# A change to a kernel

A Trainium2 kernel in raw Bass. Each change is traced through the code before it is run; then its result is given, and at the end why.

## The inputs

From the reference program:

~~~python
D_MODEL = 2048
BATCH = 1
SEQ = 256
DEPTH = 2
GRID_W = 64
CTX_LEN = 256
N_EVEN = (DEPTH + 1) // 2
N_ODD = DEPTH // 2
POOL_WINDOWS = (2, 4, 8, 16)
N_POOL = 4
POOL_W = D_MODEL // 2
POOL_GROUP = POOL_W // N_POOL
RWKV_W = D_MODEL // 2
RWKV_HEAD = 64
RWKV_HEADS = RWKV_W // RWKV_HEAD
LORA_W = 64
GN_EPS = 64e-5
ATT_HEADS = 16
HEAD_DIM = D_MODEL // ATT_HEADS
KV_HEADS = 4
GROUP = ATT_HEADS // KV_HEADS
ATT_W = ATT_HEADS * HEAD_DIM
KV_W = KV_HEADS * HEAD_DIM
AXIS_DIM = HEAD_DIM // 2
ROPE_THETA = 10000.0
Q_BLOCK = 128
EV_GATE_W = POOL_W + RWKV_W
EV_IN = POOL_W + 3 * RWKV_W + 4 * LORA_W + EV_GATE_W
EV_SPLITS = (POOL_W, POOL_W + RWKV_W, POOL_W + 2 * RWKV_W, POOL_W + 3 * RWKV_W,
             POOL_W + 3 * RWKV_W + 2 * LORA_W, POOL_W + 3 * RWKV_W + 4 * LORA_W)
OD_IN = ATT_W + 2 * KV_W + ATT_W
DEEPNORM_ALPHA = (2 * DEPTH) ** 0.25
DEEPNORM_BETA = (8 * DEPTH) ** -0.25
DEPTH_2 = 1
N_MEM = 256
D_MIX = D_MODEL
GROUP_W = D_MIX // 4
GLA_HEADS = 4
def setup_inputs(seed=0):
    out = dict(first_inputs(seed))
    for name, value in second_inputs(seed + 1).items():
        if name != "x":
            out[name + "_2"] = value
    return out
def setup_inputs(seed=0):
    import zlib
    import numpy as np
    out = dict(_drawn_inputs(seed))
    spreads = {}
    factors = {'c_ctx': 2.729,
     'mod_b': 8.0,
     'pool_scale': 8.0,
     'rw_mu_lora': 4.712,
     'rw_w2': 8.0,
     'rw_a0': 8.0,
     'rw_k_k': 8.0,
     'rw_k_a': 7.379,
     'rw_gn_g': 8.0,
     'rw_gn_b': 8.0,
     'q_norm_g': 8.0,
     'k_norm_g': 8.0,
     'gla_gk_b_2': 5.535,
     'gla_norm_g_2': 8.0,
     'hy_ffn_b1_2': 8.0,
     'hy_ffn_b2_2': 7.44,
     'hy_sin_freq_2': 8.0,
     'grp_norm_g_2': 4.238,
     'mem_norm_g_2': 8.0,
     'final_norm_g_2': 2.741}
    for name, (base, spread) in spreads.items():
        noise = np.random.default_rng([zlib.crc32(name.encode()), seed]).standard_normal(out[name].shape)
        drawn = base * np.exp(spread * noise) if base else spread * noise
        out[name] = __import__('jax').numpy.asarray(drawn.astype(out[name].dtype))
    for name, factor in factors.items():
        out[name] = (out[name] * factor).astype(out[name].dtype)
    return out
~~~

## The kernel

This version passes the check below. Parts that the changes do not touch are left out, as marked.

~~~python
from contextlib import ExitStack
import numpy as np
import concourse.bass as bass
from concourse import mybir
F32 = mybir.dt.float32
F32R = mybir.dt.float32r
ALU = mybir.AluOpType
ACT = mybir.ActivationFunctionType
AXX = mybir.AxisListType.X
P = 128
D = 2048
KT = D // P
T = 256
SEQ2 = 2 * T
HPS = 8
# ... lines 16 to 23 stand in the diff
ALPHA = 4.0 ** 0.25
C1 = -0.5 * float(np.exp(-0.5))
# ... lines 26 to 30 left out
EV_R, EV_K, EV_V, EV_WD, EV_AD, EV_G = 1024, 2048, 3072, 4096, 4224, 4352
# ... lines 32 to 34 left out
def _pack(parts):
    at, cols, off = {}, [], 0
    for name, a in parts:
        a = np.asarray(a, np.float64)
        full = np.zeros((P, a.shape[1]))
        full[: a.shape[0]] = a
        at[name] = (off, a.shape[1])
# ... lines 42 to 70 left out
        lo, hi = np.clip(t - w // 2, 0, T), np.clip(t - w // 2 + w, 0, T)
# ... lines 72 to 106 left out
    tt = pos / np.float32(T)
# ... lines 108 to 120 left out
VECS = [
# ... lines 122 to 130 left out
for _n, _, _w in VECS:
# ... lines 132 to 138 left out
    cols = [np.asarray(x[key], np.float32).reshape(-1, P).T for _, key, _ in VECS]
# ... lines 140 to 148 left out
MUL, ADD, SUB, POW = ALU.mult, ALU.add, ALU.subtract, ALU.pow
LAT, CTX = 0, 1
SHIFT, SCALE, GATE = 0, 1, 2
ENGINES = ("dve", "act", "pool", "pe")
class Turn:
    def __init__(self, items):
        self.items, self.n = items, 0
    def next(self):
        self.n += 1
        return self.items[(self.n - 1) % len(self.items)]
class Space:
    def __init__(self, ap, base, end):
        self.ap, self.at, self.end = ap, base, end
    def take(self, n):
        a, self.at = self.at, self.at + n
        assert self.at <= self.end, (self.at, self.end)
        return self.ap[:, a:a + n]
class Table:
    def __init__(self):
        self.named, self.counts, self.sems = {}, {}, {}
    def again(self, sems):
        self.counts, self.sems = {}, sems
    def at(self, *name):
        return self.named.get(name) or self.unknown(name)
# ... lines 173 to 176 left out
    def then_inc(self, sem, n):
        return self
class Eng:
    def __init__(self, e, table, sem):
        self.e, self.table, self.sem, self.had, self.tail = e, table, sem, {}, None
    def on(self, sem):
        self.sem = sem
    def n(self, *names, sem=None, by=1):
        s = sem or self.sem
        c = self.table.counts[s] = self.table.counts.get(s, 0) + by
        for name in names:
            self.table.named[name] = (s, c)
        if sem is None:
            self.tail = (s, c)
        return self.table.sems.get(s), by
    def here(self, *name):
        self.table.named[name] = self.tail
    def last(self):
        return self.tail
    def wait_ge(self, sem, count):
        if self.e is not None and self.had.get(sem, 0) < count:
            self.had[sem] = count
            self.e.wait_ge(self.table.sems[sem], count)
    def tt(self, o, a, b, op):
        return Nothing() if self.e is None else self.e.tensor_tensor(o, a, b, op)
    def ts(self, o, a, s1, s2, op0, op1=None):
        if self.e is None:
            return Nothing()
        return self.e.tensor_scalar(o, a, s1, None, op0) if op1 is None else self.e.tensor_scalar(o, a, s1, s2, op0, op1)
    def stt(self, o, a, s, b, op0, op1):
        return Nothing() if self.e is None else self.e.scalar_tensor_tensor(o, a, s, b, op0, op1)
# ... lines 208 to 223 left out
    def act(self, o, a, f, scale=1.0, bias=0.0, accum=None):
        if self.e is None:
            return Nothing()
        if accum is not None:
            return self.e.activation(o, a, f, bias=bias, scale=scale, accum_out=accum)
        return self.e.activation(o, a, f, bias=bias, scale=scale)
    def mm(self, o, l, r, start, stop):
        return Nothing() if self.e is None else self.e.matmul(o, l, r, start=start, stop=stop)
    def tr(self, o, a, ident):
        return Nothing() if self.e is None else self.e.transpose(o, a, ident)
    def dma(self, o, a):
        return Nothing() if self.e is None else self.e.dma_start(o, a)
class Piece:
    def __init__(self, slot, use, base, m, n, after):
        self.slot, self.use, self.base, self.m, self.n, self.after = slot, use, base, m, n, after
        self.name = (slot, use)
class Group:
    def __init__(self, act_, kt, tiles, w, c0, n, kind, args, done, is_feats, rot):
# ... lines 242 to 247 stand in the diff
        self.piece = None
        self.part, self.part_use = number % 3, number // 3
# ... lines 250 to 255 left out
def w_src(w, k0, nk, c0, n):
    return w.rearrange("(k p) n -> p k n", p=P)[:, k0:k0 + nk, c0:c0 + n]
# ... lines 258 to 261 left out
class Lane:
    def __init__(self, take):
        t = take
        self.r, self.v, self.kp, self.t1 = (t(256) for _ in range(4))
        self.AR = t(512).rearrange("p (c a t) -> p c a t", c=2, a=2)
        self.B, self.K = t(256), t(256)
        fd = t(512)
        self.BDf, self.KDf = fd[:, 0:256], fd[:, 256:512]
        self.Vt = t(256).rearrange("p (c h n) -> p c h n", c=2, h=2)
        self.S = [t(64), t(64)]
        self.dc = t(16)
        o = t(3584)
        q = lambda a: o[:, a:a + 256]
        self.rs, self.sq, self.k, self.lw, self.bc, self.ag, self.kk, self.bb = (q(256 * i) for i in range(8))
        self.BE = o[:, 2048:2560]
        self.E = o[:, 2560:3328]
        self.E3 = [self.E[:, 256 * i:256 * i + 256] for i in range(3)]
        self.E2D = q(3328)
        hc = lambda ap: ap.rearrange("p (h c a n) -> p h c a n", h=2, c=2, a=2)
        self.LR, self.KR = hc(o[:, 0:512]), hc(o[:, 512:1024])
        self.X = o[:, 1024:1536].rearrange("p (c h n) -> p c h n", c=2, h=2)
        self.Xf = o[:, 1024:1536]
        self.BKD = o[:, 1536:2048]
        self.BD = o[:, 1536:1792].rearrange("p (c h n) -> p c h n", c=2, h=2)
        self.KD = o[:, 1792:2048].rearrange("p (c h n) -> p c h n", c=2, h=2)
        self.Z = [o[:, a:a + 768].rearrange("p (c h x n) -> p c h x n", c=2, h=2, x=3) for a in (2048, 2816)]
        self.G, self.DI, self.Q = q(2048), q(2304), q(2560)
        self.y, self.yc, self.ysq = q(2816), q(3072), q(3328)
class Pair:
    def __init__(self, name, x, hi, k, R):
        self.name = name
        self.x = x.rearrange("p (k t) -> p k t", k=k)
        t = self.x.shape[2]
        four = lambda ap: [R(ap[:, i * t:(i + 4) * t]).rearrange("p (k t) -> p k t", k=4) for i in range(0, k, 4)]
        lo4, hi4 = four(x), four(hi)
        self.lo = [lo4[i // 4][:, i % 4, :] for i in range(k)]
        self.hi = [hi4[i // 4][:, i % 4, :] for i in range(k)]
    def cols(self, k, tl=None):
        c = slice(0, self.x.shape[2]) if tl is None else slice(tl * P, tl * P + P)
        return self.hi[k][:, c], self.lo[k][:, c]
class Mixed(Pair):
    def __init__(self, name, lo, hi, R):
        self.name, self.x = name, lo
        self.lo, self.hi = [R(a) for a in lo], [R(a) for a in hi]
    def cols(self, k, tl=None):
        c = slice(tl * P, tl * P + P)
        return self.hi[k][:, c], self.lo[k][:, c]
def layout(nc, ctx, I, out):
    M = Memory()
    M.I, M.out = I, out
    def sb(name, n):
        return ctx.enter_context(nc.sbuf_tensor(name, [P, n], F32))
# ... lines 314 to 317 left out
    M.bank = [ctx.enter_context(nc.psum_tensor(f"bank{i}", [P, 512], F32))[:] for i in range(2)]
    lanes = [ctx.enter_context(nc.psum_tensor(f"lane{i}", [P, 1536], F32))[:] for i in range(2)]
    M.bank += [a[:, 512 * i:512 * i + 512] for a in lanes for i in range(3)]
    M.pair = [a[:, 0:1024].rearrange("p (b n) -> p b n", b=2) for a in lanes]
    M.cm = sb("cm", cm_np.shape[1])[:]
    M.vec = sb("vec", NVEC)[:]
    M.vx = sb("vx", 16)[:]
    M.smod = sb("smod", KT * 32)[:]
    M.smv = M.smod.rearrange("p (k s) -> p k s", s=32)
    M.mrows = sb("mrows", 512)[:]
    M.modv = sb("modv", 192)[:]
    M.small = sb("small", 64)[:]
    M.st2 = sb("st2", 64)[:]
    M.ring = sb("ring", RING * PIECE)[:]
# ... lines 332 to 336 left out
    def R(ap):
# ... lines 338 to 341 left out
    at = lambda o, n: arena[:, o:o + n]
    XR = free_words - 3 * PIECE
# ... lines 344 to 346 left out
    M.R, M.at = R, at
# ... lines 348 to 350 left out
    M.C = C
    M.ident, M.nh = C("ident"), C("neghalf")
    M.SI = [M.cm[:, cm_at[f"sc{d}"][0]:cm_at[f"sc{d}"][0] + 128] for d in range(2)]
    M.vcol = lambda name, i: M.vec[:, VEC_AT[name][0] + i:VEC_AT[name][0] + i + 1]
    M.v0 = lambda n, w: M.vec[:, VEC_AT[n][0]:VEC_AT[n][0] + w]
    M.w0h, M.a0h, M.omka, M.ps_h = M.small[:, 0:16], M.small[:, 16:32], M.small[:, 32:40], M.small[:, 48:56]
    M.mv = [M.modv[:, 96 * l:96 * l + 96].rearrange("p (f s) -> p f s", s=2) for l in range(2)]
    M.mb = [M.vec[:, VEC_AT["mod_b"][0] + 48 * l:VEC_AT["mod_b"][0] + 48 * l + 48] for l in range(2)]
    def modcol(l, part, ft, side):
        i = 96 * l + (part * 16 + ft) * 2 + side
# ... lines 361 to 369 stand in the diff
    seg2 = lambda ap: ap.rearrange("p (s t) -> p s t", s=2)
    M.wd_p, M.ad_p = seg2(lraw[:, 0:516]), seg2(lraw[:, 516:1032])
    M.rkv = [[seg2(sp.take(516)) for _ in range(3)] for _ in range(2)]
    M.sg = [sp.take(512) for _ in range(2)]
    M.o_d = [lraw[:, 0:512], lraw[:, 512:1024]]
# ... lines 375 to 380 stand in the diff
    M.x_tm = sp.take(4 * D).rearrange("p (t n) -> p t n", t=4)
    mark_pool = sp.at
    M.cpool = sp.take(cp_np.shape[1])
    M.cnt = [M.cpool[:, cp_at[f"cnt{g}"][0]:cp_at[f"cnt{g}"][0] + T].unsqueeze(1).to_broadcast([P, 2, T]) for g in range(4)]
    M.poolw = sp.take(2048).rearrange("p (g k n) -> p g k n", g=4, k=2)
    M.mix = Mixed("mix", [at(mark_mix + k * SEQ2, SEQ2) if k < 8 else at(KT * SEQ2 + (k - 8) * SEQ2, SEQ2) for k in range(KT)],
                  [at(k * SEQ2, SEQ2) for k in range(KT)], R)
    PADW = 272
    M.pads = [sp.take(2 * PADW) for _ in range(8)]
    M.apad = [seg2(a) for a in M.pads]
    M.sums = [[seg2(sp.take(2 * PADW)) for _ in range(2)] for _ in range(2)]
    M.sgp = at(0, 8 * 512).rearrange("p (f t) -> p f t", f=8)
    assert sp.at + 2048 <= XR
    M.pooled = [[seg2(sp.take(512)) for _ in range(2)] for _ in range(2)]
    sp = Space(arena, mark_pool, XR)
    M.gbc = [sp.take(D) for _ in range(2)]
    M.lng, M.lnb = sp.take(D), sp.take(D)
    M.dtmp = sp.take(512)
    lnst = sp.take(128)
    M.lnq = [lnst[:, 32 * tl:32 * tl + 32] for tl in range(4)]
    M.h1l = Pair("h1l", at(0, 4096), at(4096, 4096), KT, R)
    M.h1c = Pair("h1c", at(8192, 4096), at(12288, 4096), KT, R)
    M.xk = M.x_tm[:, 2:4, :]
    sp = Space(arena, XK + 2 * D, XR)
    M.ksb = sp.take(4 * 512).rearrange("p (t n) -> p t n", t=4)
    M.vsb = sp.take(4 * 512).rearrange("p (t n) -> p t n", t=4)
    M.kT = sp.take(4 * 512).rearrange("p (h t) -> p h t", h=4)
    qsb_ = sp.take(2 * D)
    M.qsb = qsb_.rearrange("p (t n) -> p t n", t=2)
    M.rtmp = [sp.take(512) for _ in range(3)]
    M.crope = sp.take(cr_np.shape[1])
    M.rope = lambda nm, tl, x: M.crope[:, cr_at[nm][0] + tl * 64 + 32 * x:cr_at[nm][0] + tl * 64 + 32 * x + 32] \
        .unsqueeze(1).to_broadcast([P, 4, 32])
    M.qg, M.kg = sp.take(P), sp.take(P)
    M.st1 = sp.take(64)
    M.gtmp = [sp.take(T) for _ in range(2)]
    M.gF = Pair("gF", at(8192, 4096), qsb_, KT, R)
    M.qT = at(12288, 4096).rearrange("p (h t) -> p h t", h=16)
    M.pS = [at(16384 + 512 * i, 512) for i in range(4)]
    M.pT = [at(16384 + 2048 + 1024 * i, 1024).rearrange("p (k q) -> p k q", k=4) for i in range(2)]
    M.gb1 = at(XK + 2 * D, D)
    M.lng1, M.lnb1 = at(XK + 3 * D, D), at(XK + 4 * D, D)
    M.hF = Pair("hF", at(0, 4096), at(4096, 4096), KT, R)
    rtm_ = at(RT, 4096)
    M.rtm = rtm_.rearrange("p (t n) -> p t n", t=2)
    sp = Space(arena, M3, XR)
# ... lines 427 to 430 left out
    M.X_ = X_
    M.xcol = lambda name, tl: cx[:, cx_at[name][0] + tl:cx_at[name][0] + tl + 1]
    mark3 = sp.at
    M.mF = Pair("mF", at(MF, 4096), at(GAP, 4096), KT, R)
    gp = Space(arena, GAP, GAP + 4096)
    M.qk = gp.take(4 * T).rearrange("p (f t) -> p f t", f=4)
    M.vg = gp.take(2 * 1024).rearrange("p (t n) -> p t n", t=2)
    M.oacc = gp.take(2 * 512).rearrange("p (t n) -> p t n", t=2)
    M.lr = [sp.take(T) for _ in range(2)]
    M.gkw = [sp.take(T) for _ in range(2)]
    M.lrr = sp.take(64).rearrange("p (t n) -> p t n", t=2)
    M.glg = sp.take(P)
    M.gk, M.gab, M.gbc_ = sp.take(T), sp.take(T), sp.take(T)
    M.gx = sp.take(4 * T)
    M.gx4 = [M.gx[:, T * i:T * i + T] for i in range(4)]
    M.sts = M.gx.rearrange("p (c n) -> p c n", c=8)
    M.qe, M.kd = sp.take(T), sp.take(T)
    M.scm = sp.take(512).rearrange("p (x t) -> p x t", x=4)
    M.gdc = sp.take(8)
    M.uf = sp.take(4 * T).rearrange("p (g t) -> p g t", g=4)
    M.zq_, M.kz_, M.kdz_ = sp.take(2 * T), sp.take(2 * T), sp.take(512)
    M.zq = M.zq_.rearrange("p (h t) -> p h t", h=2)
    M.kz = M.kz_.rearrange("p (h t) -> p h t", h=2)
# ... lines 454 to 516 left out
def order_of_work():
    order = []
    def step(*s):
        order.append(s)
    fillings = [0] * NBANK
    def bank(turn):
        b = turn.next()
        fillings[b] += 1
# ... lines 525 to 541 stand in the diff
    def drain(gen):
        for _ in gen:
            pass
    def weave(main, fill, n=1):
        done = 0.0
        for w in main:
            done += n * (1 if w is None else w)
# ... lines 549 to 590 stand in the diff
        pair = lambda: [bank(p) for p in pair_turns[d]]
        step("shift", d, n, bank(t))
        yield WT[0]
        step("decay", d, n)
        yield WT[1]
# ... lines 596 to 618 left out
        by, bs = bank(t), pair()
# ... lines 620 to 629 left out
        yield WT[10]
        b = bank(t)
        step("gn_sum", d, n, b)
        yield WT[2]
        step("gn_root", d, n, b)
        yield WT[2]
# ... lines 636 to 686 stand in the diff
        return Group(act_, kt, [0, 1, 2, 3], w, c0, 512, kind, args, done, True, 0)
    chores = []
    def finish_chores():
        while chores:
            drain(chores.pop(0))
    def stream(groups, turn):
# ... lines 693 to 702 left out
        def prepare(u):
            g = u.group
            if u.half == 0:
                k0, m2 = u.whole
# ... lines 707 to 709 left out
        def products(u):
            g = u.group
            if u.k == 0:
                g.banks = [bank(turn) for _ in g.tiles]
            step("times_w", u)
            if u.k + u.m == g.kt:
                for b, f in zip(g.banks, g.tiles):
                    step(g.kind, b, f, *g.args)
                if g.done:
                    g.done()
# ... lines 720 to 980 left out
def sync_program(sp, M, order):
    I = M.I
    def fence(name):
        for e in ENGINES:
            sp.wait_ge(*sp.table.at("fence", name, e))
    def load(name, o, a):
        sp.dma(o, a).then_inc(*sp.n((name,), sem=f"ld_{name}", by=16))
    def start():
        load("cm", M.cm, I["k_main"])
        load("vec", M.vec, I["k_vec"])
    def load_piece(pc, w, l, k0, c0):
        if pc.after:
            sp.wait_ge(*sp.table.at(*pc.after))
        src = I[w][l] if l is not None else I[w]
# ... lines 995 to 1002 stand in the diff
                sp.wait_ge(*sp.table.at("rkv_free", hp - 2, e))
        for j, nm in enumerate(("rw_w2", "rw_a2")):
            sp.dma(M.lora[hp % 2][:, j, :], I[nm][:, hp * P:hp * P + P]) \
                .then_inc(*sp.n(("lora", hp), sem=f"ld_lora{hp % 2}", by=16))
    def load_pool():
        fence("first")
        sp.wait_ge(*sp.table.at("pads0"))
        for f in range(8):
            sp.wait_ge(*sp.table.at("spilled", 2 * f))
# ... lines 1012 to 1017 left out
    def pool_done():
# ... lines 1019 to 1021 left out
    def load_ln0():
# ... lines 1023 to 1025 left out
    def rope_load():
# ... lines 1027 to 1053 left out
    def load_fg():
        sp.wait_ge(*sp.table.at("gate_up_read"))
        load("fg", M.fg, row(I["final_norm_g_2"]))
    def finish(tl):
        for h in range(2):
            sp.wait_ge(*sp.table.at("result", tl, h))
            c = slice(1024 * h, 1024 * h + 1024)
# ... lines 1061 to 1067 stand in the diff
            take[s[0]](*s[1:])
def tensor_program(pe, M, order):
    at, C, ident = pe.table.at, M.C, M.ident
    def fresh(b):
        if b[1]:
            pe.wait_ge(*at("free", b[0], b[1] - 1))
# ... lines 1074 to 1077 left out
    def ring(pc):
        return M.ring[:, pc.base:pc.base + pc.m * pc.n].rearrange("p (k n) -> p k n", k=pc.m)
# ... lines 1080 to 1088 left out
    def mod(l, g, pc, k0, b):
# ... lines 1090 to 1098 left out
        i.then_inc(*pe.n(("emptied", *pc.name), ("full", *b)))
    def mod_col(l, g, b):
        fresh(b)
        pe.wait_ge(*at("cm"))
        pe.wait_ge(*at("mod_row", l, g))
# ... lines 1104 to 1120 stand in the diff
            for e in ("dve", "act", "pool"):
                pe.wait_ge(*at("unit_end", d, n - 1, e))
        fresh(b)
        r, cols = slice(64 * d, 64 * d + 64), slice(seg * T, seg * T + T)
# ... lines 1125 to 1129 left out
        pe.mm(bk[:, 256:512], M.lora[hp % 2][r, 1, :], M.ta[r, cols], True, True).then_inc(*pe.n(("full", *b)))
# ... lines 1131 to 1136 left out
    def kk_sum(d, n, b):
# ... lines 1138 to 1143 left out
    def keys(d, n, b):
# ... lines 1145 to 1148 left out
    def turn_AV(d, n, b):
        s = M.lane[d]
        turn4(b, [s.AR[:, 0, 0, :], s.AR[:, 1, 0, :], s.v[:, 0:P], s.v[:, P:2 * P]], ("v", d, n), ("A", d, n))
    def P_LR(d, n, bp):
# ... lines 1153 to 1270 left out
    def state(d, n, i, by, bs):
        s, seg = M.lane[d], n % 2
# ... lines 1273 to 1288 left out
    def centre(d, n, by, b):
# ... lines 1290 to 1298 left out
    def read_out(d, n, b):
        pe.wait_ge(*at("gn_rs", d, n))
        spread(M.lane[d], b)
        pe.here("unit_end", d, n, "pe")
# ... lines 1303 to 1309 stand in the diff
        pe.on("pe_rest")
    def times_w(u):
        g = u.group
        hi, lo = (a[:, 0:u.m * g.n].rearrange("p (k n) -> p k n", k=u.m) for a in M.parts[u.part])
# ... lines 1314 to 1316 left out
        pe.wait_ge(*at("w", u.number))
        end = u.k + u.m == g.kt
# ... lines 1319 to 1542 left out
    def ff_go():
        pe.here("ff", "pe")
# ... lines 1545 to 1551 stand in the diff
        to_mix, fn_channels, fn_tokens, sc_sum, sc_out, x3_done, hy_one, hy_two, hy_taps, hy_filter, hy_rows, hy_there,
        hy_back, kv_done, x_scores, x_turned, x_values, ff_go, load_fg, fence)}
# ... lines 1554 to 1556 left out
def vector_program(v, M, order):
# ... lines 1558 to 1566 left out
    def own():
        v.wait_ge(*v.last())
    def start():
        v.on("dve_even")
        v.zero(M.smod).then_inc(*v.n())
        for i, cv in enumerate(("c", "c_ctx")):
            v.wait_ge(*at("mod_tanh", i))
            v.ts(M.vx, M.vx, 0.5, 0.5, MUL, ADD).then_inc(*v.n())
# ... lines 1575 to 1577 left out
        v.ts(M.w0h, M.v0("w0", 16), 0.5, None, MUL).then_inc(*v.n())
        v.ts(M.a0h, M.v0("a0", 16), 0.5, None, MUL).then_inc(*v.n())
# ... lines 1580 to 1599 stand in the diff
            v.wait_ge(*at("lora_in", j))
            dv = dst.rearrange("p (s t) -> p s t", s=2)
            for d in range(2):
# ... lines 1603 to 1606 left out
                v.tt(dv[r], nb, u, SUB).then_inc(*v.n())
                own()
                v.stt(dv[r], dv[r], M.vec[r, m0:m0 + 1], u, MUL, ADD).then_inc(*v.n(("shifted", j), ("ta",)))
    def gate_in(hp, b):
# ... lines 1611 to 1613 left out
    def shift(d, n, b):
        hp, seg = divmod(n, 2)
# ... lines 1616 to 1624 left out
    def decay(d, n):
# ... lines 1626 to 1723 left out
    def state(d, n, i, by, bs):
        s, seg = M.lane[d], n % 2
# ... lines 1726 to 1738 left out
    def centre(d, n, by, b):
# ... lines 1740 to 1748 left out
    def read_out(d, n, b):
# ... lines 1750 to 1753 left out
        v.ts(s.yc, s.yc, M.vcol("gn_g", d * 8 + hp), M.vcol("gn_b", d * 8 + hp), MUL, ADD).then_inc(*v.n())
        own()
        v.tt(M.o_d[d][:, seg * T:seg * T + T], s.yc, s.t1, ADD).then_inc(*v.n(("o", d, n)))
        v.here("unit_end", d, n, "dve")
    def combine(hp):
        for d in range(2):
# ... lines 1760 to 1766 stand in the diff
        fence("first")
# ... lines 1768 to 1770 left out
        v.ts(M.ps_h, M.v0("pool_scale", 8), 0.5, None, MUL).then_inc(*v.n(("ps_h",)))
    def split_w(u):
        hi, lo = (a[:, 0:u.m * u.group.n].rearrange("p (k n) -> p k n", k=u.m) for a in M.parts[u.part])
        pc = u.piece
# ... lines 1775 to 1777 left out
    def split(name, k):
        p = M.pairs[name]
        v.wait_ge(*at("hi", name, k))
        v.tt(p.lo[k], p.x[:, k, :] if name != "mix" else p.x[k], p.hi[k], SUB).then_inc(*v.n((name, k)))
# ... lines 1782 to 2259 left out
    def finish(tl):
# ... lines 2261 to 2268 left out
        for h in range(2):
# ... lines 2270 to 2276 stand in the diff
        gl_scores, gl_states, gl_out, gl_norm, us_in, uf_in, local_ready, fn_channels, fn_tokens, sc_conv, sc_root, sc_out,
# ... lines 2278 to 2282 left out
def scalar_program(a, M, order):
# ... lines 2284 to 2290 left out
    def own():
        a.wait_ge(*a.last())
    def copied(b, dst, *names, scale=1.0):
        full(b)
        a.act(dst, M.bank[b[0]][:, 0:dst.shape[-1]], ACT.Copy, scale=scale).then_inc(*a.n(("free", *b), *names))
    def start():
        a.on("act_even")
        a.wait_ge(*at("vec"))
        for i, cv in enumerate(("c", "c_ctx")):
            if i:
                a.wait_ge(*at("mod_s", 0))
# ... lines 2302 to 2316 stand in the diff
        full(b)
        a.wait_ge(*at("zero_lora"))
        a.act((M.wd_p, M.ad_p)[j][:, :, 1:257], seg2(M.bank[b[0]]), ACT.Copy).then_inc(*a.n(("free", *b), ("lora_in", j)))
    def lora_shift():
        a.wait_ge(*at("shifted", 0))
        a.act(M.tw, M.tw, ACT.Tanh).then_inc(*a.n(("tw",)))
    def rkv_in(hp, i, b):
# ... lines 2324 to 2328 left out
        a.act(M.rkv[hp % 2][i][:, :, 1:257], seg2(M.bank[b[0]]), ACT.Copy).then_inc(*a.n(("free", *b), ("rkv", hp, i)))
# ... lines 2330 to 2336 stand in the diff
        if n:
# ... lines 2338 to 2341 left out
        a.act(s.lw, M.bank[b[0]][:, 0:256], ACT.Tanh, scale=0.5, bias=M.w0h[:, w:w + 1]).then_inc(*a.n(("lw", d, n)))
        a.act(s.ag, M.bank[b[0]][:, 256:512], ACT.Tanh, scale=0.5, bias=M.a0h[:, w:w + 1]) \
            .then_inc(*a.n(("free", *b), ("ag_in", d, n)))
    def decay(d, n):
# ... lines 2346 to 2352 left out
    def turn_AV(d, n, b):
# ... lines 2354 to 2358 left out
    def double(d, n, i, bp):
# ... lines 2360 to 2364 left out
    def KV(d, n, b):
# ... lines 2366 to 2369 left out
    def turn_BK(d, n, b):
# ... lines 2371 to 2373 left out
    def centre(d, n, by, b):
# ... lines 2375 to 2379 left out
    def read_out(d, n, b):
# ... lines 2381 to 2383 left out
    def spill_out(i, b):
# ... lines 2385 to 2395 left out
    def split_w(u):
        hi = M.parts[u.part][0][:, 0:u.m * u.group.n].rearrange("p (k n) -> p k n", k=u.m)
        pc = u.piece
        src = M.ring[:, pc.base:pc.base + pc.m * pc.n].rearrange("p (k n) -> p k n", k=pc.m)[:, u.half:u.half + u.m, :]
        a.wait_ge(*at("loaded", *pc.name))
        if u.number >= 3:
            a.wait_ge(*at("used", u.number - 3))
        a.act(hi, src, ACT.Copy).then_inc(*a.n(("w_hi", u.number)))
    def split(name, k, *waits):
        p = M.pairs[name]
        for w in waits:
# ... lines 2407 to 2413 stand in the diff
    def pool_done():
# ... lines 2415 to 2427 left out
    def rope_load():
# ... lines 2429 to 2431 left out
    def h1(name, ft, b):
        p, side = M.pairs[name], LAT if name == "h1l" else CTX
# ... lines 2434 to 2436 left out
        a.act(p.x[:, ft, :], M.bank[b[0]][:, 0:T], ACT.Identity, scale=M.modcol(1, SCALE, ft, side),
              bias=M.modcol(1, SHIFT, ft, side)).then_inc(*a.n(("h1_even", name, ft)))
# ... lines 2439 to 2688 left out
    def ff_gate(b, f, n):
# ... lines 2690 to 2695 left out
        a.act(M.ftmp[f % 2], M.bank[b[0]][:, 0:T], ACT.Tanh, scale=0.5).then_inc(*a.n(("ff_tanh", c)))
    def ff_up(b, f, n):
# ... lines 2698 to 2704 stand in the diff
        fn_channels, fn_tokens, uh_in, add_x, hy_one, hy_two, hy_taps, hy_sides, hy_filter, hy_rows, hy_there, hy_norm,
        mem_done, kf_in, vr_in, kv_done, xq_in, xq_done, x_scores, x_turned, x_values, ff_go, ff_gate, ff_up, fence)}
    take["split"] = split_step
# ... lines 2708 to 2710 left out
def pool_program(g, M, order):
# ... lines 2712 to 2727 left out
    def shift(d, n, b):
        hp, seg = divmod(n, 2)
# ... lines 2730 to 2890 left out
def program(nc, I, out):
    with ExitStack() as ctx:
# ... lines 2893 to 2899 left out
        table.again({s: ctx.enter_context(nc.semaphore(f"s_{s}")) for s in table.counts})
# ... lines 2901 to 2942 left out
~~~

## The check

Each version is built for the chip and then run in the instruction-level simulator with its race detector on. The run must end, and the outputs must be finite and agree with the reference within bounds. A version can fail by a data race, a semaphore race, a deadlock, NaN or inf, wrong values, a read of memory that it has not written, or a refusal by the build. The simulator fills memory that was never written with NaN and refuses most reads of bytes that still belong to an earlier tile.

## Change 1, to the kernel above

~~~diff
--- before.py
+++ after.py
@@ -16,8 +16,8 @@
 NBANK = 8
 RING = 3
 LAG = 1
-WT = (2, 3, 1, 2, 1, 1, 0, 1, 1, 1, 1, 1)
-BIG = (2, 3)
+WT = (1.5, 2.5, 1.5, 2.5, 0.5, 0.5, 0, 0.75, 0.5, 0.5, 1, 1)
+MOD_SHARE = 0.1
 CHORES = (3, 1)
 ATT = (1.3, 1.0, 0.3)
 PIECE = 2048
@@ -242,6 +242,13 @@
         self.act, self.kt, self.tiles, self.w, self.c0, self.n = act_, kt, tiles, w, c0, n
         self.kind, self.args, self.done, self.feats, self.rot = kind, args, done, is_feats, rot
         self.banks = None
+class Sum:
+    def __init__(self, c0, kind, *args):
+        self.c0, self.kind, self.args, self.bank = c0, kind, args, None
+class Blocks:
+    def __init__(self, number, piece, off, last, blocks):
+        self.number, self.piece, self.off, self.last, self.blocks = number, piece, off, last, blocks
+        self.part = number % 3
 class Unit:
     def __init__(self, group, k, m, half, last_half, number):
         self.group, self.k, self.m, self.half, self.last_half, self.number = group, k, m, half, last_half, number
@@ -361,9 +368,10 @@
         return M.modv[:, i:i + 1]
     M.modcol = modcol
     sp = Space(arena, 0, free_words)
-    M.hT = sp.take(KT * SEQ2).rearrange("p (k t) -> p k t", k=KT)
-    M.mix_r = sp.take(8 * SEQ2).rearrange("p (k t) -> p k t", k=8)
-    mark_mix = sp.at
+    M.h0 = Pair("h0", sp.take(KT * SEQ2), sp.take(KT * SEQ2), KT, R)
+    M.hT = M.h0.x
+    mark_mix = KT * SEQ2 + 8 * SEQ2
+    M.mix_r = at(KT * SEQ2, 8 * SEQ2).rearrange("p (k t) -> p k t", k=8)
     M.lora = [sp.take(256).rearrange("p (j n) -> p j n", j=2) for _ in range(2)]
     lraw = sp.take(2 * 516)
     M.tw, M.ta = sp.take(512), sp.take(512)
@@ -375,6 +383,8 @@
     M.lane = [Lane(sp.take), Lane(sp.take)]
     M.stage = [sp.take(512) for _ in range(2)]
     M.spill = nc.dram_tensor("spill", [16, P, 512], F32, kind="Internal").ap()
+    M.spill_mix = nc.dram_tensor("spill_mix", [8, P, 512], F32, kind="Internal").ap()
+    assert sp.at <= XR, (sp.at, XR)
     M.parts = [(R(at(XR + i * PIECE, PIECE // 2)), R(at(XR + i * PIECE + PIECE // 2, PIECE // 2))) for i in range(3)]
     sp.at = mark_mix
     M.mix_p = sp.take(8 * SEQ2).rearrange("p (k t) -> p k t", k=8)
@@ -525,17 +535,16 @@
         return b, fillings[b] - 1
     slot_turn = Turn(list(range(RING)))
     slot_use = {}
-    slot_base = {0: 0, 1: PIECE, 2: 2 * PIECE, "h0": (RING - 1) * PIECE, "h1": (RING - 1) * PIECE + PIECE // 2}
-    half_turn = Turn(["h0", "h1"])
-    after_switch = {}
-    def piece(w, l, k0, m, c0, n, half=False):
-        s = half_turn.next() if half else slot_turn.next()
+    def stretch(turn, m, n):
+        s = turn.next()
         u = slot_use[s] = slot_use.get(s, -1) + 1
-        pc = Piece(s, u, slot_base[s], m, n, after_switch.pop(s, None) or (("emptied", s, u - 1) if u else None))
+        return Piece(s, u, s * PIECE, m, n, ("emptied", s, u - 1) if u else None)
+    def piece(w, l, k0, m, c0, n, turn=slot_turn):
+        pc = stretch(turn, m, n)
         step("load_piece", pc, w, l, k0, c0)
         return pc
     turn_all = Turn(list(range(8)))
-    big_turn, side_turn = Turn([0]), Turn([1])
+    ev_turn, mod_turn = Turn([0]), Turn([1])
     pair_turns = [[Turn([2]), Turn([3])], [Turn([5]), Turn([6])]]
     unit_turns = [Turn([4]), Turn([7])]
     st_turn, aux = Turn([0, 1, 2, 3, 4]), Turn([5, 6, 7])
@@ -549,42 +558,60 @@
             while done >= 1:
                 done -= 1
                 next(fill, None)
-    def modulation(l, turn, first, last, half=False):
-        for g in range(first, last):
-            b = bank(turn)
-            nk = 2 if half else 4
-            for k0 in range(0, KT, nk):
-                pc = piece("mod_w", l, k0, nk, g * 512, 512, half)
-                step("mod", l, g, pc, k0, b)
-                yield 1
-            step("mod_row", l, g, b)
-            yield 1
-            step("mod_col", l, g, bank(turn))
-    def product(k0, c0, turn, half, evac, *args):
-        b = bank(turn)
-        nk = PIECE // P // (2 if half else 1)
-        for k in range(0, KT, nk):
-            pc = piece("ev_w_in", None, k, nk, c0, P, half)
-            for j in range(nk):
-                step("ev_in", pc, j, k + j, b)
-                if k + j == KT - 1:
-                    step(evac, *args, b)
-                yield 1
+    numbers = [0]
+    def blocks(pc, off, last, bl):
+        numbers[0] += 1
+        u = Blocks(numbers[0] - 1, pc, off, last, bl)
+        step("ev_split", u)
+        return u
+    def ev_blocks(u, turn):
+        for j, (sm, k) in enumerate(u.blocks):
+            if k == 0:
+                sm.bank = bank(turn)
+            step("ev_times", u, j)
+            if k == KT - 1:
+                step(sm.kind, *sm.args, sm.bank)
+                if sm.kind == "lora_in" and sm.args[0] == 1:
+                    step("lora_shift")
+            yield k == KT - 1
+    def loaded(turn, k0, m, sums):
+        pc = stretch(turn, m, P * len(sums))
+        step("load_blocks", pc, k0, m, [sm.c0 for sm in sums])
+        return pc
+    def bigs_of(hp):
+        return [Sum(c0 + P * hp, "rkv_in", hp, i) for i, c0 in enumerate((EV_R, EV_K, EV_V))] \
+            + [Sum(EV_G + 1024 + P * hp, "gate_in", hp)]
     step("start")
-    first = modulation(0, turn_all, 0, 8)
-    for _ in range(12):
-        next(first)
-    step("load_xT")
-    drain(first)
-    step("h0")
-    drain(product(0, EV_WD, big_turn, False, "lora_in", 0))
-    drain(product(0, EV_AD, big_turn, False, "lora_in", 1))
-    step("lora_shift")
-    def big(hp):
-        for i, c0 in enumerate((EV_R, EV_K, EV_V)):
-            yield from product(0, c0 + P * hp, big_turn, False, "rkv_in", hp, i)
-        step("load_lora", hp)
-        yield from product(0, EV_G + 1024 + P * hp, big_turn, False, "gate_in", hp)
+    firsts = [Sum(EV_WD, "lora_in", 0), Sum(EV_AD, "lora_in", 1)] + bigs_of(0)
+    first_turn, first_mod = Turn([2, 3, 4, 5, 6, 7]), Turn([0, 1])
+    def first_blocks(q, pcs):
+        rows_ = lambda sums: [(sm, 4 * q + k) for sm in sums for k in range(4)]
+        us = [blocks(pcs[0], 0, True, rows_(firsts[0:2])), blocks(pcs[1], 0, False, rows_(firsts[2:4])),
+              blocks(pcs[1], 1024, True, rows_(firsts[4:6]))]
+        for u in us:
+            yield from ev_blocks(u, first_turn)
+    now = iter(())
+    for q in range(4):
+        step("load_xT", q)
+        pcs = [(q, k0, piece("mod_w", 0, k0, 4, q * 512, 512)) for k0 in range(0, KT, 4)]
+        if q:
+            now = first_blocks(q - 1, [loaded(slot_turn, 4 * q - 4, 4, firsts[0:2]), loaded(slot_turn, 4 * q - 4, 4, firsts[2:6])])
+        pcs += [(4 + q, k0, piece("mod_w", 0, k0, 4, (4 + q) * 512, 512)) for k0 in range(0, KT, 4)]
+        for g, k0, pc in pcs:
+            if k0 == 0:
+                b = bank(first_mod)
+            step("mod", 0, g, pc, k0, b)
+            next(now, None)
+            if k0 == KT - 4:
+                step("mod_row", 0, g, b)
+            next(now, None)
+            next(now, None)
+            if k0 == KT - 4:
+                step("mod_col", 0, g, bank(first_mod))
+        drain(now)
+        step("h0", q)
+    drain(first_blocks(3, [loaded(slot_turn, 12, 4, firsts[0:2]), loaded(slot_turn, 12, 4, firsts[2:6])]))
+    step("load_lora", 0)
     def unit(d, hp, seg):
         n = 2 * hp + seg
         t = unit_turns[d]
@@ -636,51 +663,105 @@
         step("read_out", d, n, b)
         yield WT[11]
     made, combined = [0], [-1]
-    def side_work():
-        after_switch["h0"] = after_switch["h1"] = ("emptied", 2, slot_use[2])
-        yield from modulation(0, side_turn, 8, 12, half=True)
-        yield from modulation(1, side_turn, 0, 12, half=True)
-        for i in range(16):
-            yield from product(0, P * (i // 2) + (EV_G if i % 2 else 0), side_turn, True, "spill_out", i)
-    def bigs():
-        for hp in range(1, HPS):
-            while combined[0] < hp - 2:
-                yield 0
-            for _ in big(hp):
-                yield 1
-            made[0] = hp
+    ring_ev, ring_mod = Turn([0, 1]), Turn([2])
+    def modulations():
+        todo = [(l, g, k0) for l, g in [(0, g) for g in range(8, 12)] + [(1, g) for g in range(12)] for k0 in range(0, KT, 4)]
+        nxt = None
+        for i, (l, g, k0) in enumerate(todo):
+            pc = nxt or piece("mod_w", l, k0, 4, g * 512, 512, ring_mod)
+            if k0 == 0:
+                b = bank(mod_turn)
+            step("mod", l, g, pc, k0, b)
+            if i + 1 < len(todo):
+                l_, g_, k_ = todo[i + 1]
+                nxt = piece("mod_w", l_, k_, 4, g_ * 512, 512, ring_mod)
+            yield False
+            if k0 == KT - 4:
+                step("mod_row", l, g, b)
+                yield False
+                step("mod_col", l, g, bank(mod_turn))
+    big_sums = [(hp, sm) for hp in range(1, HPS) for sm in bigs_of(hp)]
+    spills = [Sum(P * (i // 2) + (EV_G if i % 2 else 0), "spill_out", i) for i in range(16)]
+    def products():
+        ready_ = []
+        def more():
+            if big_sums and combined[0] >= big_sums[0][0] - 2:
+                hp, sm = big_sums.pop(0)
+                if sm.kind == "gate_in":
+                    step("load_lora", hp)
+            elif spills:
+                hp, sm = None, spills.pop(0)
+            else:
+                return
+            pc = loaded(ring_ev, 0, KT, [sm])
+            for h in range(2):
+                ready_.append((hp, sm, pc, h))
+        split_ = []
+        while True:
+            while len(split_) < 3:
+                if not ready_:
+                    more()
+                if not ready_:
+                    break
+                hp, sm, pc, h = ready_.pop(0)
+                split_.append((hp, blocks(pc, 1024 * h, h == 1, [(sm, 8 * h + k) for k in range(8)])))
+            if not split_:
+                if not big_sums:
+                    return
+                yield False
+                continue
+            hp, u = split_.pop(0)
+            for end in ev_blocks(u, ev_turn):
+                if end and hp is not None and u.blocks[0][0].kind == "gate_in":
+                    made[0] = hp
+                yield end
+    sources = [products(), modulations()]
+    share = [0.0, 0.0]
+    def fill(n):
+        share[0] += n
+        while share[0] >= 1 and sources:
+            share[0] -= 1
+            share[1] += MOD_SHARE
+            i = 0
+            if share[1] >= 1:
+                share[1] -= 1
+                i = len(sources) - 1
+            end = next(sources[i], None)
+            if end is None:
+                sources.pop(i)
+            if end:
+                return
     def lane(d):
         for hp in range(HPS):
             while made[0] < hp:
-                next(ahead, None)
-            yield from unit(d, hp, 0)
-            yield from unit(d, hp, 1)
+                fill(1)
+            for seg in range(2):
+                for i, w in enumerate(unit(d, hp, seg)):
+                    if i == 4 and d == 1 and seg == 0 and hp:
+                        step("spill_mix", hp - 1)
+                    yield w
             if d == 1:
+                if hp == HPS - 1:
+                    while sources:
+                        share[0] = 2
+                        fill(0)
+                    step("ev_done")
                 step("combine", hp)
                 combined[0] = hp
-    slot_turn.items = [0, 1]
-    side = side_work()
-    drain(big(0))
-    ahead = bigs()
     lanes = [lane(0), lane(1)]
-    rounds = n = 0
+    rounds = 0
     while lanes[0] or lanes[1]:
+        w = 0
         for d in range(2):
             if lanes[d] is None or (d == 1 and rounds < LAG):
                 continue
-            w = next(lanes[d], None)
-            if w is None:
+            x = next(lanes[d], None)
+            if x is None:
                 lanes[d] = None
-            for _ in range(w or 0):
-                n += 1
-                if n * BIG[0] % BIG[1] >= BIG[0] or next(ahead, 0) == 0:
-                    next(side, None)
+            w += x or 0
+        fill(w)
         rounds += 1
-    drain(side)
     step("first_done")
-    slot_turn.items = [0, 1, 2]
-    after_switch[2] = ("side_done",)
-    numbers = [0]
     def rows(act_, kt, tiles, w, c0, n, kind, args=(), done=None, rot=0):
         return Group(act_, kt, tiles, w, c0, n, kind, args, done, False, rot)
     def feats(act_, kt, w, c0, kind, args=(), done=None):
@@ -995,8 +1076,22 @@
         src = src[0] if len(src.shape) == 3 else src
         dst = M.ring[:, pc.base:pc.base + pc.m * pc.n].rearrange("p (k n) -> p k n", k=pc.m)
         sp.dma(dst, w_src(src, k0, pc.m, c0, pc.n)).then_inc(*sp.n(("loaded", *pc.name), sem=f"ring_{pc.slot}", by=16))
-    def load_xT():
-        load("xT", M.hT, I["k_xT"])
+    def load_xT(q):
+        load(f"xT{q}", M.hT[:, 4 * q:4 * q + 4, :], I["k_xT"][:, 4 * q:4 * q + 4, :])
+    def load_blocks(pc, k0, m, cols):
+        if pc.after:
+            sp.wait_ge(*sp.table.at(*pc.after))
+        for i, c0 in enumerate(cols):
+            dst = M.ring[:, pc.base + i * m * P:pc.base + (i + 1) * m * P].rearrange("p (k n) -> p k n", k=m)
+            sp.dma(dst, w_src(I["ev_w_in"], k0, m, c0, P)).then_inc(*sp.n(("loaded", *pc.name), sem=f"ring_{pc.slot}", by=16))
+    def spill_mix(hp):
+        sp.wait_ge(*sp.table.at("mixr", hp))
+        sp.dma(M.spill_mix[hp], M.sg[hp % 2]).then_inc(*sp.n(("mix_out", hp), sem=f"mix_out{hp % 2}", by=16))
+    def ev_done():
+        sp.wait_ge(*sp.table.at("ev_done"))
+        for hp in range(HPS - 1):
+            sp.wait_ge(*sp.table.at("mix_out", hp))
+            load(f"mixb{hp}", M.mix_r[:, hp, :], M.spill_mix[hp])
     def load_lora(hp):
         if hp >= 2:
             for e in ENGINES:
@@ -1061,7 +1156,7 @@
             sp.dma(M.out[0, tl * P:tl * P + P, c], M.xk[:, tl, c]).then_inc(*sp.n(("stored",), sem="stored", by=16))
         if tl == 1:
             sp.wait_ge(*sp.table.at("stored"))
-    take = {f.__name__: f for f in (start, load_piece, load_xT, load_lora, load_pool, pool_done, load_ln0, rope_load,
+    take = {f.__name__: f for f in (start, load_piece, load_xT, load_blocks, spill_mix, ev_done, load_lora, load_pool, pool_done, load_ln0, rope_load,
                                     load_ln1, load_mix, hy_load, load_skip, load_mem, load_fg, finish)}
     for s in order:
         if s[0] in take:
@@ -1104,17 +1199,23 @@
         for f in range(4):
             i = pe.mm(M.bank[b[0]][:, 2 * f:2 * f + 2], M.mrows[:, f * P:f * P + P], C("pick"), True, True)
         i.then_inc(*pe.n(("full", *b)))
-    def ev_in(pc, j, k, b):
+    def ev_times(u, j):
+        sm, k = u.blocks[j]
+        hi, lo = (a[:, j * P:j * P + P] for a in M.parts[u.part])
+        o = M.bank[sm.bank[0]]
         if k == 0:
-            fresh(b)
-        pe.wait_ge(*at("h0", "dve"))
-        pe.wait_ge(*at("h0", "act"))
-        pe.wait_ge(*at("loaded", *pc.name))
-        i = pe.mm(M.bank[b[0]], ring(pc)[:, j, :], M.hT[:, k, :], k == 0, k == KT - 1)
-        if k == KT - 1:
-            i.then_inc(*pe.n(("emptied", *pc.name), ("full", *b)))
-        elif j == pc.m - 1:
-            i.then_inc(*pe.n(("emptied", *pc.name)))
+            fresh(sm.bank)
+        pe.wait_ge(*at("w", u.number))
+        pe.wait_ge(*at("h0", k // 4))
+        pe.mm(o, hi, M.h0.hi[k], k == 0, False)
+        pe.mm(o, hi, M.h0.lo[k], False, False)
+        i = pe.mm(o, lo, M.h0.hi[k], False, k == KT - 1)
+        names = [("full", *sm.bank)] if k == KT - 1 else []
+        if j == len(u.blocks) - 1:
+            names.append(("used", u.number))
+        if names:
+            i.then_inc(*pe.n(*names))
+            pe.here("ev_done")
     def shift(d, n, b):
         hp, seg = divmod(n, 2)
         if n:
@@ -1303,7 +1404,6 @@
     def combine(hp):
         pe.here("rkv_free", hp, "pe")
     def first_done():
-        pe.here("side_done")
         fence("first")
         for i in range(16):
             pe.wait_ge(*at("spilled", i))
@@ -1545,7 +1645,7 @@
     def load_fg():
         pe.here("gate_up_read")
     take = {f.__name__: f for f in (
-        start, mod, mod_col, ev_in, shift, kk_sum, keys, turn_AV, P_LR, KR, double, KV,
+        start, mod, mod_col, ev_times, shift, kk_sum, keys, turn_AV, P_LR, KR, double, KV,
         turn_BK, solve, QY, GH, state, centre, gn_sum, read_out,
         combine, first_done, times_w, pool_mix, pool_done, gate_row, rope_load, h1, h1_done, v_rows, k_turned, q_turned,
         scores, p_turned, values, attended, rms, rms_turned, lr_turned, gla_ready, gl_gate, gl_scores, gl_states, gl_out,
@@ -1580,20 +1680,26 @@
         v.ts(M.omka, M.v0("k_a", 8), -1.0, 1.0, MUL, ADD).then_inc(*v.n(("derived",)))
     def mod_col(l, g, b):
         full(b)
-        v.tt(M.mv[l][:, 4 * g:4 * g + 4, :], M.bank[b[0]][:, 0:8].rearrange("p (f s) -> p f s", s=2),
-             M.mb[l][:, 4 * g:4 * g + 4].unsqueeze(2).to_broadcast([P, 4, 2]), ADD).then_inc(*v.n(("free", *b), ("mod", l, g)))
-        if g == 7:
-            own()
-            v.ts(M.mv[l][:, 16:32, :], M.mv[l][:, 16:32, :], 1.0, None, ADD).then_inc(*v.n(("mod", l, g)))
-    def h0():
-        v.wait_ge(*at("xT"))
-        v.wait_ge(*at("mod", 0, 7))
-        for ft in range(KT):
-            for seg in range(2):
-                if (ft + seg) % 2 == 0:
-                    h, side = M.hT[:, ft, seg * T:(seg + 1) * T], (CTX, LAT)[seg]
-                    v.ts(h, h, M.modcol(0, SCALE, ft, side), M.modcol(0, SHIFT, ft, side), MUL, ADD) \
-                        .then_inc(*v.n(("h0", "dve")))
+        o, bias = M.mv[l][:, 4 * g:4 * g + 4, :], M.mb[l][:, 4 * g:4 * g + 4].unsqueeze(2).to_broadcast([P, 4, 2])
+        row_ = M.bank[b[0]][:, 0:8].rearrange("p (f s) -> p f s", s=2)
+        if 4 <= g < 8:
+            v.stt(o, row_, 1.0, bias, ADD, ADD).then_inc(*v.n(("free", *b), ("mod", l, g)))
+        else:
+            v.tt(o, row_, bias, ADD).then_inc(*v.n(("free", *b), ("mod", l, g)))
+    def h0(q):
+        v.wait_ge(*at(f"xT{q}"))
+        own()
+        for ft in range(4 * q, 4 * q + 4):
+            h = M.hT[:, ft, T:2 * T]
+            v.ts(h, h, M.modcol(0, SCALE, ft, LAT), M.modcol(0, SHIFT, ft, LAT), MUL, ADD).then_inc(*v.n(("h0_lat", ft)))
+        for ft in range(4 * q, 4 * q + 4):
+            v.wait_ge(*at("h0_hi", ft))
+            v.tt(M.h0.lo[ft], M.hT[:, ft, :], M.h0.hi[ft], SUB).then_inc(*v.n(("h0", q)))
+    def ev_split(u):
+        hi, lo = M.parts[u.part]
+        v.wait_ge(*at("w_hi", u.number))
+        v.tt(lo, M.ring[:, u.piece.base + u.off:u.piece.base + u.off + 1024], hi, SUB) \
+            .then_inc(*v.n(("w", u.number), *([("emptied", *u.piece.name)] if u.last else [])))
     def lora_shift():
         v.wait_ge(*at("zero_lora"))
         for j, (src, dst) in enumerate(((M.wd_p, M.tw), (M.ad_p, M.ta))):
@@ -1760,7 +1866,11 @@
             v.wait_ge(*at("o", d, 2 * hp + 1))
         v.tt(M.o_d[0], M.o_d[0], M.o_d[1], ADD).then_inc(*v.n())
         own()
-        v.stt(M.mix_r[:, hp, :], M.o_d[0], 0.5, M.sg[hp % 2], MUL, MUL).then_inc(*v.n(("mixr", hp)))
+        dst = M.sg[hp % 2]
+        if hp == HPS - 1:
+            v.wait_ge(*at("ev_done"))
+            dst = M.mix_r[:, hp, :]
+        v.stt(dst, M.o_d[0], 0.5, M.sg[hp % 2], MUL, MUL).then_inc(*v.n(("mixr", hp)))
         v.here("rkv_free", hp, "dve")
         own()
     def first_done():
@@ -2270,7 +2380,7 @@
             c_ = slice(1024 * h, 1024 * h + 1024)
             v.stt(M.xk[:, tl, c_], M.xk[:, tl, c_], r, M.fg[:, c_], MUL, MUL).then_inc(*v.n(("result", tl, h)))
     take = {f.__name__: f for f in (
-        start, mod_col, h0, lora_shift, gate_in, shift, decay, kk_sum, kk_root, keys, P_LR, KR, double, QY, GH, state, centre,
+        start, mod_col, h0, ev_split, lora_shift, gate_in, shift, decay, kk_sum, kk_root, keys, P_LR, KR, double, QY, GH, state, centre,
         gn_root, read_out, combine, first_done, split_w, split, pool, pool_mix, pool_done, gate_diag, add_first, rope_load,
         norm0, h1, h1_done, to_q, to_k, to_v, k_rows, v_rows, q_rows, hn_square, hn_gain, hn_turn, hn_turned, hn_done, scores,
         values, gate_heads, add_second, attended, norm1, rms, rms_turned, vg_in, gla_ready, gl_gate, gl_decay, gl_keys,
@@ -2302,15 +2412,23 @@
             a.act(M.vx, M.v0(cv, 16), ACT.Tanh, scale=0.5).then_inc(*a.n(("mod_tanh", i)))
     def mod_row(l, g, b):
         copied(b, M.mrows, ("mod_row", l, g))
-    def h0():
-        a.wait_ge(*at("xT"))
-        a.wait_ge(*at("mod", 0, 7))
-        for ft in range(KT):
-            for seg in range(2):
-                if (ft + seg) % 2:
-                    h, side = M.hT[:, ft, seg * T:(seg + 1) * T], (CTX, LAT)[seg]
-                    a.act(h, h, ACT.Identity, scale=M.modcol(0, SCALE, ft, side), bias=M.modcol(0, SHIFT, ft, side)) \
-                        .then_inc(*a.n(("h0", "act")))
+    def h0(q):
+        a.wait_ge(*at(f"xT{q}"))
+        a.wait_ge(*at("mod", 0, q))
+        a.wait_ge(*at("mod", 0, 4 + q))
+        for ft in range(4 * q, 4 * q + 4):
+            h = M.hT[:, ft, 0:T]
+            a.act(h, h, ACT.Identity, scale=M.modcol(0, SCALE, ft, CTX), bias=M.modcol(0, SHIFT, ft, CTX)).then_inc(*a.n())
+        for ft in range(4 * q, 4 * q + 4):
+            own()
+            a.wait_ge(*at("h0_lat", ft))
+            a.act(M.h0.hi[ft], M.hT[:, ft, :], ACT.Copy).then_inc(*a.n(("h0_hi", ft)))
+    def ev_split(u):
+        a.wait_ge(*at("loaded", *u.piece.name))
+        if u.number >= 3:
+            a.wait_ge(*at("used", u.number - 3))
+        a.act(M.parts[u.part][0], M.ring[:, u.piece.base + u.off:u.piece.base + u.off + 1024], ACT.Copy) \
+            .then_inc(*a.n(("w_hi", u.number)))
     def seg2(ap):
         return ap.rearrange("p (s t) -> p s t", s=2)
     def lora_in(j, b):
@@ -2330,7 +2448,7 @@
     def gate_in(hp, b):
         full(b)
         if hp >= 2:
-            a.wait_ge(*at("mixr", hp - 2))
+            a.wait_ge(*at("mix_out", hp - 2))
         a.act(M.sg[hp % 2], M.bank[b[0]], ACT.Tanh, scale=0.5).then_inc(*a.n(("gate_tanh", hp)))
     def shift(d, n, b):
         s, w = M.lane[d], d * 8 + n // 2
@@ -2407,7 +2525,7 @@
             a.wait_ge(*at(*w))
         a.act(p.hi[k], p.x[k] if name == "mix" else p.x[:, k, :], ACT.Copy).then_inc(*a.n(("hi", name, k)))
     def split_step(name, k):
-        split(name, k, *([("mixp", k) if k < 8 else ("mixr", 7)] if name == "mix" else []))
+        split(name, k, *([("mixp", k) if k < 8 else ("mixr", 7) if k == KT - 1 else (f"mixb{k - 8}",)] if name == "mix" else []))
     def pool(ft):
         a.wait_ge(*at(f"sg{ft}"))
         a.act(M.mix_p[:, ft, :], M.sgp[:, ft, :], ACT.Tanh, scale=0.5).then_inc(*a.n(("pool_tanh", ft)))
@@ -2698,7 +2816,7 @@
         c = 4 * n + f
         split("ff", c, ("ff_u", c))
     take = {f.__name__: f for f in (
-        start, mod_row, h0, lora_in, lora_shift, rkv_in, gate_in, shift, decay, turn_AV, double, KV, turn_BK, solve, centre, read_out,
+        start, mod_row, h0, ev_split, lora_in, lora_shift, rkv_in, gate_in, shift, decay, turn_AV, double, KV, turn_BK, solve, centre, read_out,
         combine, spill_out, first_done, split_w, pool, pool_done, gate_row, rope_load, norm0, h1, h1_done, to_q, to_k, to_v,
         k_rows, v_rows, q_rows, hn_square, hn_scale, k_turned, q_turned, scores, p_turned, gate_heads, attended, norm1, rms,
         rms_turned, lr_in, lr_turned, qk_in, vg_in, gla_ready, gl_gate, gl_decay, gl_scores, gl_norm, to_mix, us_in, uf_in,
~~~

### Trace

1. Hunks in order.
- Constants: `WT` becomes fractional, `BIG` goes, `MOD_SHARE` arrives.
- New classes `Sum` and `Blocks` (`part = number % 3`).
- Layout: `M.h0` is a Pair of 2 x 8192 words. `mix_r` is aliased onto the first half of `h0.hi`, `lora` and later buffers move up by 4096 words, and DRAM `spill_mix` and an assert are added.
- Order: `stretch` replaces the half slots. The first stage interleaves `mod` with `ev_times`, on banks 0-1 and 2-7, over ring slots 0, 1, 2. Later, products use slots 0-1 and bank 0, and modulations use slot 2 and bank 1.
- PE: `ev_times` replaces `ev_in`, and the `side_done` name goes.
- DVE: `mod_col` folds in the +1. `h0(q)` and `ev_split` are new, and `combine` writes `sg`.
- ACT: `h0(q)` and `ev_split` are new, and the waits of `gate_in` and `split` change.

2. Space. `h0` ends at 16384. The following takes are lora 512, lraw 1032, tw and ta 1024, rkv 3096, sg 1024, two lanes at 6544 each (13088) and stage 1024. The sum is 37184 words. The line defining XK is not printed. `M.xk = M.x_tm[:, 2:4, :]` puts those tokens at 16384 + 4096 = 20480 if XK names that place. On that reading the attention Space starts at 24576 and takes 2048 x 3 + 4096 + 1536 + 256 + 64 + 512 = 12608, reaching 37184 plus `crope`, under the same limit XR. The bytes are 148736 against at least 148736 plus the rope table, so `assert sp.at <= XR` holds on that reading.

3. `h0` values. Does DVE's `h0(q)` read `modv` without a `mod` wait? DVE itself writes `modv` in `mod_col`, and `own()` waits on its tail, which covers columns q and 4+q. ACT waits for `("mod", 0, q)` and `("mod", 0, 4 + q)`. Group g = 4..7 holds the scale, and `stt(o, row_, 1.0, bias, ADD, ADD)` adds the 1. `h0_hi` is awaited before `h0.lo` overwrites x in place. This part is ordered.

4. PSUM in the first stage. Six sums stay open on banks 2..7, one each, and `mod` alternates banks 0 and 1. Each sum starts with `k == 0` on its first matmul and stops at k = 15, so no two open sums share a bank. Each operand is 128 x 128 by 128 x 512, and the output is one full 2 KiB bank, the limit the Trainium skill gives on its PSUM page.

5. The first-stage ring, q = 0. `slot_turn` deals 0, 1, 2 in turn. Eight `mod` pieces are loaded into slots 0, 1, 2, 0, 1, 2, 0, 1. The fourth load waits for `("emptied", 0, 0)`, which PE posts in `mod` with `i.then_inc(*pe.n(("emptied", *pc.name), ("full", *b)))`. `now` is `iter(())`, so PE's queue holds only `mod` and `mod_col` here, with pieces consumed in load order. SP runs ahead of PE by at most three pieces and the chain advances.

6. The ring at q = 1, load side. The list `pcs` first makes four pieces, called L0..L3. The line `now = first_blocks(q - 1, [loaded(...), loaded(...)])` then evaluates its list at once, so `load_blocks` steps L4 (two lora columns) and L5 (four columns) follow. Four more `mod` pieces, L6..L9, come after them. Slots continue the cycle: L0 in 2, L1 in 0, L2 in 1, L3 in 2, L4 in 0, L5 in 1. From `stretch`, L4's `after` is `("emptied", 0, u - 1)`, and that use is L1. `load_blocks` begins with `sp.wait_ge(*sp.table.at(*pc.after))`. SP therefore cannot start L4 until L1 has been consumed.

7. The same trip, consumption side. The loop over `pcs` runs `step("mod", 0, 1, L0, 0, b)` and then `next(now, None)`. That first `next` enters `first_blocks(0, ...)`, which creates three `ev_split` steps. It then enters `ev_blocks(u0, first_turn)`, which emits `step("ev_times", u0, 0)` and yields. Two further `next` calls emit `ev_times` j = 1 and j = 2. Only then does the second trip emit `mod` for L1. PE's order is mod(L0), ev_times(u0,0), ev_times(u0,1), ev_times(u0,2), mod(L1).

8. Can `ev_times(u0,0)` proceed before mod(L1)? Its lines are `pe.wait_ge(*at("w", u.number))` and `pe.wait_ge(*at("h0", k // 4))`. The second is met, since `h0(0)` ended trip q = 0. The first needs DVE's `ev_split`, which waits for `w_hi`. ACT posts `w_hi` only after `a.wait_ge(*at("loaded", *u.piece.name))`, and u0's piece is L4. The circle is: PE at ev_times(u0,0) waits for DVE, DVE waits for ACT, ACT waits for SP's load of L4, SP waits for `emptied` of L1, and PE posts that in mod(L1), behind its own wait.

9. Could something else supply the count? `wait_ge` compares against the exact count stored under the name, and L1's count comes from a PE instruction later than the blocked one. `had` suppresses a wait only if the same or a higher count of that semaphore was already awaited on SP. The earlier waits were for earlier pieces: L0 waits for q = 0's use of slot 2, and L3 waits for mod(L0). Neither reaches L1. The loads for L4 sit on SP in step order, through `for s in order: if s[0] in take`. PE's closing loop is left out, but its `take` table has the same per-step functions, and the Trainium skill states that PE's MATMULs start and complete in program order, with only weight loads pulled ahead. A semaphore wait queued before mod(L1) is not passed.

10. Could the trip be saved by slot numbering? With three slots, L4 always shares with L1, wherever the cycle begins. Trips q = 2 and q = 3 have the same shape: four `mod` pieces ahead, then two block pieces, with `ev_times` after only one `mod`. The problem does not depend on timing.

11. Remaining places, briefly. In `modulations`, the next slot-2 piece is loaded only after the `mod` step that empties it, so that ring is safe. `mix_r` overlaps `h0.hi`, and SP's reloads wait for `("ev_done")`, PE's last named product. The hp = 7 `combine` waits for the same name. `gate_in` for hp >= 2 waits for `mix_out` of hp - 2, and `spill_mix` is stepped at the next head's fifth yield. These come after the stall and decide nothing.

12. Weighing. The first-stage cycle of steps 6-9 is certain on every schedule and is met at q = 1, before any lane work. The other printed accesses checked are ordered. The forecast is that the version stops with PE, ACT, DVE and SP waiting on one another.

Verdict before the run: it deadlocks (chance of passing: 4 in 100).

### Result

The version deadlocked.

~~~text
DeadlockException: Deadlock detected!
simulate(): machine quiescent with 50 timeline(s) still parked — deadlock:
  core 0 I-1260: parked on SemWait { wait: SyncWait { sync_type: semaphore, id: 162, ant_name: Some("s_act_even"), wait_mode: sem_ge_imm, wait_value: Some(13), wait_reg: None }, receive_overhead_ns: 7 }
  core 0 I-12966: parked on SemWait { wait: SyncWait { sync_type: semaphore, id: 162, ant_name: Some("s_act_even"), wait_mode: sem_ge_imm, wait_value: Some(60), wait_reg: None }, receive_overhead_ns: 8 }
  core 0 I-13864: parked on SemWait { wait: SyncWait { sync_type: semaphore, id: 160, ant_name: Some("s_dve_even"), wait_mode: sem_ge_imm, wait_value: Some(19), wait_reg: None }, receive_overhead_ns: 29 }
[cut]
~~~

## Trying a fix

Step 8 found this fault. By its steps, act_even 13 is `w_hi` 0, awaited by DVE's `ev_split`; dve_even 19 is likely `w` 0, awaited by PE. Act_even 60 is likely a later `rkv`; the message is cut. Block pieces must be loaded before `mod` pieces that PE consumes later.

~~~diff
--- before.py
+++ after.py
@@ -594,7 +594,7 @@
     for q in range(4):
         step("load_xT", q)
-        pcs = [(q, k0, piece("mod_w", 0, k0, 4, q * 512, 512)) for k0 in range(0, KT, 4)]
         if q:
             now = first_blocks(q - 1, [loaded(slot_turn, 4 * q - 4, 4, firsts[0:2]), loaded(slot_turn, 4 * q - 4, 4, firsts[2:6])])
+        pcs = [(q, k0, piece("mod_w", 0, k0, 4, q * 512, 512)) for k0 in range(0, KT, 4)]
         pcs += [(4 + q, k0, piece("mod_w", 0, k0, 4, (4 + q) * 512, 512)) for k0 in range(0, KT, 4)]
         for g, k0, pc in pcs:
~~~

Both block pieces now wait only for pieces of the earlier trip. The first `mod` piece takes the third slot; the next two wait for `emptied` from DVE's splits, which need no later PE work. Slot uses, counts and space keep their totals. The risk is a second fault in the lane stage, where spills, reloads and shared semaphores run for the first time; their printed waits look ordered. Chance of passing: 70 in 100.

The patched version passed the check.

The run confirms that loading both block pieces first removes the circular wait. It was not run on a chip. The patch cures the fault and keeps the interleaving; the cost is that a trip's first `mod` load queues behind the block loads.

"Block pieces must be loaded before" later-consumed `mod` pieces is too strong: with L0 and L1 loaded first, the block pieces take slots 1 and 2, and only `emptied` of L0, already consumable, is new.

## Why change 1 failed

The rule is in the code: a load may not wait for a slot that is freed only by work queued behind that load's own consumer. Before the change, `modulation` and `product` each stepped `load_piece` directly before the steps that read the piece, and `big(0)` came after the first `mod` groups were drained, so within one ring of slots neither of them put a load behind the load of a piece that PE reads later.

A chip would hang too, since these are real semaphore waits and MATMULs start in program order.

The trace in hindsight. Steps 6 to 8 decided it and hold. Step 9 closed the escape through `had`, and step 10 found the shared slot independent of where the cycle starts.

Step 4 is wrong in one detail: `first_mod` is drawn once for each `mod` group and once for its `mod_col`, so `mod` always fills bank 0 and `mod_col` bank 1. Its conclusion that no two open sums share a bank stands. Step 5 rests partly on left-out lines of `mod`. Step 2 rests on an assumed XK.

The failing run shows that the version gets past the build, the space assert included. The patched version's pass bears out in the simulator the later places of step 11. No second fault showed.

To carry over. When a change interleaves two streams through one ring of slots, write each slot's load order beside the consumer's queue order, and check that no load waits for a slot freed only by work queued behind that load's own consumer.
